# A change to a kernel

A Trainium2 kernel in Tile. Each change is traced through the code before it is run; then its result is given, and at the end why.

## The inputs

From the reference program:

~~~python
D_MODEL = 1024
BATCH = 1
SEQ = 512
DEPTH = 1
NSA_HEADS = 8
NSA_KV_GROUPS = 2
NSA_HEAD_DIM = 64
CMP_LEN = 32
CMP_STRIDE = 16
CMP_HIDDEN = 128
SLC_LEN = 64
N_SELECT = 16
WINDOW = 512
Q_BLOCK = 128
FORCE_SCORE = 1e4
HGRN_HEADS = 4
HGRN_KEY_DIM = 128
HGRN_VAL_DIM = 128
HGRN_CHUNK = 64
D_FF = -(-8 * D_MODEL // (3 * 256)) * 256
RMS_EPS = 1e-6
NSA_WIDTH = NSA_HEADS * NSA_HEAD_DIM
NSA_KV_WIDTH = NSA_KV_GROUPS * NSA_HEAD_DIM
HGRN_KEY_WIDTH = HGRN_HEADS * HGRN_KEY_DIM
HGRN_VAL_WIDTH = HGRN_HEADS * HGRN_VAL_DIM
MIX_WIDTH = NSA_WIDTH + HGRN_VAL_WIDTH
IN_SIZES = (NSA_WIDTH,) + (NSA_KV_WIDTH,) * 6 + (3 * NSA_HEADS, HGRN_KEY_WIDTH, HGRN_KEY_WIDTH, HGRN_VAL_WIDTH, HGRN_VAL_WIDTH)
IN_WIDTH = sum(IN_SIZES)
DEPTH_2 = 2
HEAD_DIM = 64
ROPE_THETA = 10000.0
BLOCK = 128
NORM_EPS = 1e-6
NEG_INF = -1e30
DA_HEADS = D_MODEL // (2 * HEAD_DIM)
DA_QK = DA_HEADS * 2 * HEAD_DIM
DA_V = DA_HEADS * 2 * HEAD_DIM
WINDOW_2 = 128
SW_HEADS = D_MODEL // HEAD_DIM
def setup_inputs(seed=0):
    out = dict(first_inputs(seed))
    for name, value in second_inputs(seed + 1).items():
        if name != "x":
            out[name + "_2"] = value
    return out
def setup_inputs(seed=0):
    import zlib
    import numpy as np
    out = dict(_drawn_inputs(seed))
    spreads = {}
    factors = {'norm_mix': 2.956,
     'q_norm': 8.0,
     'k_norm': 8.0,
     'hgrn_o_norm': 5.601,
     'norm_ffn': 3.302,
     'attn_norm_2': 3.063,
     'ffn_norm_2': 3.749,
     'da_q_norm_2': 6.359,
     'da_k_norm_2': 6.313,
     'da_subln_2': 4.28,
     'kv_norm_2': 8.0,
     'k_norm_2': 8.0,
     'sw_q_norm_2': 8.0,
     'sw_sinks_2': 195.788}
    for name, (base, spread) in spreads.items():
        noise = np.random.default_rng([zlib.crc32(name.encode()), seed]).standard_normal(out[name].shape)
        drawn = base * np.exp(spread * noise) if base else spread * noise
        out[name] = jnp.asarray(drawn.astype(out[name].dtype))
    for name, factor in factors.items():
        out[name] = (out[name] * factor).astype(out[name].dtype)
    return out
~~~

## The kernel

This version passes the check below. Parts that the changes do not touch are left out, as marked.

~~~python
import heapq
import math
from contextlib import ExitStack
import numpy as np
import concourse.bass as bass
import concourse.tile as tile
from concourse import mybir
F32 = mybir.dt.float32
F32R = mybir.dt.float32r
I32 = mybir.dt.int32
U8 = mybir.dt.uint8
AF = mybir.ActivationFunctionType
ALU = mybir.AluOpType
# ... lines 14 to 20 stand in the diff
PM_N = 6
L1 = [2.0]
# ... lines 23 to 28 left out
LIMIT = [5, 3, 3]
RATIO = [0.52, 1.0, 2.0, 0.8]
T = 512
NB = T // P
D = 1024
DT = D // P
FF = 2816
# ... lines 36 to 38 left out
C_Q, C_KC, C_KS, C_GATE, C_HQ, C_HF, C_HI, C_HG = 0, 512, 768, 1280, 1304, 1816, 2328, 2840
# ... lines 40 to 63 left out
class Weaver:
    def __init__(self):
        self.t = 0.0
        self.q = []
        self.n = 0
    def spawn(self, gen, delay=0.0):
        heapq.heappush(self.q, (self.t + delay, self.n, gen))
        self.n += 1
# ... lines 72 to 74 left out
        _, n, gen = heapq.heappop(self.q)
# ... lines 76 to 85 left out
    def run(self, gen):
        for _ in gen:
            self.due()
    def until(self, cond):
        while not cond():
            if not self.step():
                assert self.q
                self.idle()
    def weave(self, starts, limit, fills=(), ratio=0.0):
        live = [0]
# ... lines 96 to 123 left out
    def flush(self):
        while self.q:
            if not self.step():
                self.idle()
def seq(*gens):
    for g in gens:
        yield from g
def emit(ctx, tc, I, out, stop=None):
# ... lines 132 to 151 stand in the diff
    def tr(o, i):
# ... lines 153 to 187 stand in the diff
            a = g.kts[p0]
# ... lines 189 to 194 stand in the diff
            pi, o, n = subs[j]
# ... lines 196 to 208 stand in the diff
    def gemm(g, xs, evac):
        N, n = g.N, len(g.kts)
        def done(j, b):
# ... lines 212 to 218 stand in the diff
                k0 = p0
                for si, sk in grp:
                    h, l = need(si, si)
                    for j in range(nj):
                        for s in range(sk):
                            sl = slice(s * N + j * P, s * N + (j + 1) * P)
# ... lines 225 to 229 left out
        else:
            ps = [bank() for _ in range(NB)]
            for p0, grp in g.groups:
# ... lines 233 to 236 left out
                for tb in range(NB):
                    for s, w_ in enumerate(ws):
                        xh_, xl_ = xs(p0 + s)
                        tsl = slice(tb * P, (tb + 1) * P)
                        mm3(ps[tb][:, :N], (xh_[:, tsl], xl_[:, tsl]), w_, N, p0 + s == 0, p0 + s == n - 1)
# ... lines 242 to 287 stand in the diff
    for b in range(NB):
        nc.sync.dma_start(xt[b], x2[b * P:(b + 1) * P, :])
# ... lines 290 to 303 left out
    def add_rows(name, n, src=None):
# ... lines 305 to 319 left out
    def pcol(name, k=0, n=1):
        return pT[:, PR[name] + k:PR[name] + k + n]
    def bcast(ap, n):
        return bass.AP(tensor=ap.tensor, offset=ap.offset, ap=[[0, P], [1, n]])
    def rms_pow(o, ss, mul, n, eps=EPS):
        t_ = sm_.tile([P, n], F32, name="rp", tag=f"rp{n}")
# ... lines 326 to 336 stand in the diff
            k %= 4
            return h[:, k:k + n], l[:, k:k + n]
# ... lines 339 to 363 stand in the diff
            yield 3.0
            ps = bank()
            for b in range(NB):
                mmf(ps[:, b:b + 1], s.acc[:, b * P:(b + 1) * P], ones, 1)
# ... lines 368 to 390 stand in the diff
            yield from gemm(G[name, part, d0], lambda k: xs(4 * part + k), residual(d0, nm))
    def dump(stage):
# ... lines 393 to 398 stand in the diff
    ev_turn = [0]
    def evac_copy(dst, src):
        ev_turn[0] += 1
        if ev_turn[0] % 2:
            act.activation(dst, src, AF.Copy)
        else:
            dve.tensor_copy(dst, src)
    ss0 = xp.tile([P, NB], F32, name="ss0")
    for b in range(NB):
        for hf in range(2):
            ps = bank()
            for d in range(4):
                tr(ps[:, d * P:(d + 1) * P], xt[b][:, (hf * 4 + d) * P:(hf * 4 + d + 1) * P])
            evac_copy(xT[:, hf * 4:hf * 4 + 4, b * P:(b + 1) * P], ps.rearrange("p (d t) -> p d t", d=4))
# ... lines 413 to 419 stand in the diff
        split_act(nm.a[0], d, xT[:, d], pcol("norm_mix", d))
    for b in range(NB):
        junk = xinp.tile([P, D], F32, name="junk", tag="junk", bufs=1)
# ... lines 423 to 432 stand in the diff
    lbb = cp.tile([P, 4], F32, name="lbb")
    lt = cp.tile([P, 4], F32, name="lt")
    dve.tensor_sub(lt, pcol("hgrn_lb_logits", 0, 4), pcol("hgrn_lb_logits", 4, 4))
    act.activation(lt, lt, AF.Tanh, scale=0.5)
# ... lines 437 to 454 left out
    c1, c2 = 6.25, 0.033203125
# ... lines 456 to 460 left out
    act.activation(sinT, ang, AF.Sin)
# ... lines 462 to 468 stand in the diff
        act.activation(ev[0:64], tpv[0:64], AF.Copy)
# ... lines 470 to 473 left out
        ps = bank()
# ... lines 475 to 480 left out
    def transposed(pl, src, nb, bufs=3):
        tp = bank()
        for b in range(nb):
            tr(tp[:, b * P:(b + 1) * P], src[:, b * P:(b + 1) * P])
# ... lines 485 to 501 stand in the diff
        sq = npool.tile([P, NB, 8], F32, name="sq")
        nsq = npool.tile([P, NB, 8], F32, name="nsq")
        gates = npool.tile([P, NB, 8, 3], F32, name="gates")
        KC = npool.tile([P, 2, 32], F32, name="KC")
        VC = [npool.tile([P, 4, 64], F32, name=f"VC{g}") for g in range(2)]
# ... lines 507 to 513 stand in the diff
                act.activation(ct, ps[:, :256].rearrange("p (a d) -> p a d", a=4)[:, :, None, :]
                               .to_broadcast([P, 4, 2, 64]), AF.Copy, scale=nm.rc[:, tb:tb + 1])
# ... lines 516 to 532 left out
                if tb == NB - 1:
                    cmp_ready.append(1)
# ... lines 535 to 541 stand in the diff
                while not cmp_ready:
# ... lines 543 to 615 left out
            def k_chain():
# ... lines 617 to 627 left out
                for a in range(2):
                    for g in range(2):
                        tp = bank()
# ... lines 631 to 637 stand in the diff
                        dve.scalar_tensor_tensor(kl, tp, gk, kh.bitcast(F32), op0=ALU.mult, op1=ALU.subtract)
# ... lines 639 to 642 left out
            def ev_q(tb, ps):
# ... lines 644 to 652 left out
                pool.tensor_scalar(nsq[:, tb], sq[:, tb], -1.0, None, op0=ALU.mult)
                tp = bank()
# ... lines 655 to 669 stand in the diff
            def f(j, ps):
                h = h0 + j
                t_ = tpool.tile([P, T], F32, name="t1", tag="t1")
                dve.tensor_mul(t_, ps, nm.R)
                act.activation(t_, t_, AF.Tanh, scale=0.5)
                pool.tensor_scalar(fT[:, h], t_, lba[:, h:h + 1], lbb[:, h:h + 1], op0=ALU.mult, op1=ALU.add)
            return f
        def ev_hq(h0):
            def f(j, ps):
                h = h0 + j
                t_ = tpool.tile([P, T], F32, name="t1", tag="t1")
                u_ = tpool.tile([P, T], F32, name="t2", tag="t2", bufs=1)
                dve.tensor_mul(t_, ps, nm.R)
                act.activation(u_, t_, AF.Tanh, scale=0.5)
                dve.scalar_tensor_tensor(qT[:, h], u_, 1.0, t_, op0=ALU.add, op1=ALU.mult)
# ... lines 685 to 705 left out
            def finish():
                yield 3.0
                tp = bank()
                af = acc[0].rearrange("p h d -> p (h d)")
                for a in range(4):
                    tr(tp[:, a * P:(a + 1) * P], af[:, a * P:(a + 1) * P])
                tv = tp.rearrange("p (a t) -> p a t", a=4)
                o = qb * P
                mh, ml = mix.part(0, 4)
                act.activation(mh[:, :, o:o + P], tv, AF.Copy)
                dve.tensor_sub(ml[:, :, o:o + P], tv, mh[:, :, o:o + P].bitcast(F32))
# ... lines 717 to 723 left out
                pc = tpool.tile([P, 8, 32], F32, name="pc", tag="pc", bufs=2)
# ... lines 725 to 748 left out
                pm = tpool.tile([P, T], F32, name="pm", tag="pm", bufs=PM_N)
# ... lines 750 to 773 left out
        fill += [(always, lambda n_=n_, h0=h0, e=e: gemm(G[n_, h0], A, e(h0))) for h0 in (0, 2)
                 for n_, e in (("hf", ev_f), ("hq", ev_hq))]
        W.weave([u for qb in range(NB) for u in nsa_block(qb)], LIMIT[0], fill, RATIO[0])
# ... lines 777 to 783 stand in the diff
            u_ = gp.tile([P, 512], F32, name="t2", tag="t2", bufs=2)
            dve.tensor_scalar(t_, ps, nm.rc[:, tb:tb + 1], None, op0=ALU.mult)
# ... lines 786 to 788 left out
        def hgrn_head(h):
# ... lines 790 to 792 left out
            at = gp.tile([P, 10, P], F32, name="at", tag="at", bufs=3)
# ... lines 794 to 853 left out
            on = gp.tile([P, 512], F32, name="on", tag="on", bufs=2)
            for tb in range(NB):
                sl = slice(tb * P, (tb + 1) * P)
# ... lines 857 to 860 left out
            for tb in range(NB):
                tr(tp[:, tb * P:(tb + 1) * P], on[:, tb * P:(tb + 1) * P])
            split_act(mix, 4 + h, tp, og25)
# ... lines 864 to 934 stand in the diff
        C = pl.tile([P, NB, n, 64], F32, name=name + "C")
        S = pl.tile([P, NB, n, 64], F32, name=name + "S")
# ... lines 937 to 947 left out
    def norm_rope(pl, ps, n, nv, C, S, tb, rcs):
# ... lines 949 to 964 left out
        else:
            Cb, S1, S2 = C[:, tb, None], S[:, tb, None, :, 0:32], S[:, tb, None, :, 32:64]
# ... lines 967 to 971 left out
    def key_chain(pl, ps, nv, C, S, tb, rcs, K, done):
# ... lines 973 to 979 stand in the diff
        tp = bank()
        for i in range(4):
            tr(tp[:, i * P:(i + 1) * P], kd[:, i].rearrange("p a b -> p (a b)"))
        o = tb * P
        kh, kl = (k_[:, :, o:o + P] for k_ in K)
        tv = tp.rearrange("p (i t) -> p i t", i=4)
        act.activation(kh, tv, AF.Copy)
        dve.tensor_sub(kl, tv, kh.bitcast(F32))
        done.append(tb)
    def query_chain(pl, ps, nv, C, S, tb, rcs, Qs, sqs, qbufs):
        r_, ss = norm_rope(pl, ps, 4, nv, C, S, tb, rcs)
        s_ = pl.tile([P, 4], F32, name="sq", tag="sq", bufs=8)
        ns_ = pl.tile([P, 4], F32, name="nsq", tag="nsq", bufs=8)
        rms_pow(s_, ss, 1.0 / 64, 4)
        pool.tensor_scalar(s_, s_, 0.125, None, op0=ALU.mult)
        pool.tensor_scalar(ns_, s_, -1.0, None, op0=ALU.mult)
        sqs[tb] = (s_, ns_)
        yield LQ[0]
        tp = bank()
        for i in range(2):
            tr(tp[:, i * P:(i + 1) * P], r_[:, 2 * i:2 * i + 2].rearrange("p a b -> p (a b)"))
# ... lines 1001 to 1009 stand in the diff
            with ExitStack() as gt:
                tp_ = gt.enter_context(opened("datmp"))
# ... lines 1012 to 1017 left out
                CK, SK = rope_table(dp, "k", gk, 2)
# ... lines 1019 to 1027 left out
            dp = ds.enter_context(opened("da2"))
            class Group:
                pass
            def make(hg):
                g = Group()
                g.K, g.V, g.Q, g.s, g.kd, g.vd = None, None, [None] * NB, [None] * NB, [], []
                g.done = 0
# ... lines 1035 to 1044 stand in the diff
                    act.activation(g.V[:, tb], ps[:, :256], AF.Copy, scale=nm.rc[:, tb:tb + 1])
                    g.vd.append(tb)
# ... lines 1047 to 1049 left out
            def units(hg, g):
                def block(qb):
                    N = P * (qb + 1)
# ... lines 1053 to 1065 left out
                            pm = dp.tile([P, T], F32, name="pm", tag="pm", bufs=PM_DA)
# ... lines 1067 to 1097 left out
                        on = dp.tile([P, 256], F32, name="on", tag="u", bufs=2)
# ... lines 1099 to 1121 left out
            W.run(gs_[0].gemm())
            fill = [(lambda g=g: g == 1 or gs_[g - 2].done == NB, gs_[g].gemm) for g in range(1, 4)]
# ... lines 1124 to 1140 stand in the diff
            gk = dp.tile([P, 64], F32, name="gk")
            sink = dp.tile([P, 16], F32, name="sink")
            nc.scalar.dma_start(gk, bcast(I["k_norm_2"], 64))
            nc.scalar.dma_start(gq, bcast(I["sw_q_norm_2"], 64))
# ... lines 1145 to 1160 stand in the diff
                def ev_q(tb, ps):
# ... lines 1162 to 1168 stand in the diff
                    c0 = max(0, qb - 1) * P
                    nk = 1 if qb == 0 else 2
                    N = nk * P
                    st = {}
                    def start():
# ... lines 1174 to 1176 left out
                        st["den"] = den = sm_.tile([P, 4], F32, name="den", tag="den")
                        st["es"] = es = sm_.tile([P, 4], F32, name="es", tag="es")
                        mx = sm_.tile([P, 4], F32, name="mx4", tag="mx4")
                        nb = sm_.tile([P, 4], F32, name="nb4", tag="nb4")
                        sk = sink[:, hg * 4:hg * 4 + 4]
# ... lines 1182 to 1188 stand in the diff
                                yield 0.5
# ... lines 1190 to 1194 left out
                        for h in range(4):
                            act.activation(pms[h][:, :N], pms[h][:, :N], AF.Exp, bias=nb[:, h:h + 1],
                                           scale=sqt[:, h:h + 1], accum_out=den[:, h:h + 1])
# ... lines 1198 to 1213 left out
                        on = dp.tile([P, 4, 64], F32, name="on", tag="on", bufs=2)
# ... lines 1215 to 1229 left out
            W.run(q_gemm(0))
            fill = [(lambda g=g: g == 1 or done.count(g - 2) == NB, lambda g=g: q_gemm(g)) for g in range(1, 4)]
# ... lines 1232 to 1245 stand in the diff
        'attn_norm_2', 'ffn_norm_2', 'w_gate_up_2', 'w_down_2', 'da_w_qkv_2', 'da_q_norm_2', 'da_k_norm_2',
        'da_lambda_2', 'da_subln_2', 'da_w_o_2', 'kv_norm_2', 'w_kv_2', 'k_norm_2', 'sw_w_q_2', 'sw_q_norm_2',
# ... lines 1248 to 1265 left out
~~~

## The check

Each version is built for the chip and then run in the instruction-level simulator with its race detector on. The run must end, and the outputs must be finite and agree with the reference within bounds. A version can fail by a data race, a semaphore race, a deadlock, NaN or inf, wrong values, a read of memory that it has not written, or a refusal by the build. The simulator fills memory that was never written with NaN and refuses most reads of bytes that still belong to an earlier tile. Tile gives a tile its slot at its first write; tiles of one tag take their slots in the order in which the code first writes them, while other ready work may be reordered; a deadlock over slots is found when the kernel is built.

## Change 1, to the kernel above

~~~diff
--- before.py
+++ after.py
@@ -14,7 +14,9 @@
 AX = mybir.AxisListType
 PSUM = bass.MemoryType.PSUM
 P = 128
-RAW = 3
+RAW = 2
+SLOTS = 9
+KD = 1
 AHEAD = 3
 LO_POOL = [4]
 PM_DA = 4
@@ -132,20 +134,21 @@
     nc = tc.nc
     pe, act, dve, pool = nc.tensor, nc.scalar, nc.vector, nc.gpsimd
     W = Weaver()
-    def opened(name, bufs=1, space=None):
-        return tc.tile_pool(name=name, bufs=bufs, reuse_waits="tile", **({"space": space} if space is not None else {}))
+    def opened(name, bufs=1, space=None, side="left"):
+        if space is not None:
+            return tc.tile_pool(name=name, bufs=bufs, reuse_waits="tile", space=space)
+        return tc.tile_pool(name=name, bufs=bufs, reuse_waits="tile", side=side)
     cp = ctx.enter_context(opened("cp"))
     xp = ctx.enter_context(opened("xp"))
-    ap_ = ctx.enter_context(opened("actp", 12))
     wp = ctx.enter_context(opened("wp"))
     sm_ = ctx.enter_context(opened("small", 4))
     pp = ctx.enter_context(opened("pp", 8, PSUM))
     ctx.enter_context(tc.manual_schedule(engines={mybir.EngineType.PE}))
     def bank():
         return pp.tile([P, 512], F32, name="b", tag="b")
-    def mmr(o, l, r, n, start, stop):
+    def mmr(o, l, r, n, start, stop, **kw):
         W.t += max(0.109, n * 0.000423) if n >= 256 else 0.213
-        return pe.matmul(o, l, r, start=start, stop=stop)
+        return pe.matmul(o, l, r, start=start, stop=stop, **kw)
     def mmf(o, l, r, n, start=True, stop=True):
         W.t += max(0.215, n * 0.0017)
         return pe.matmul(o, l, r, start=start, stop=stop)
@@ -153,35 +156,44 @@
         W.t += 0.109
         k = i.shape[0]
         return pe.transpose(o, i, ident[:k, :k])
-    def mm3(o, a, b, n, first, last):
+    def mm3(o, a, b, n, first, last, **kw):
         (ah, al), (bh, bl) = a, b
-        mmr(o, ah, bh, n, first, False)
-        mmr(o, ah, bl, n, False, False)
-        mmr(o, al, bh, n, False, last)
+        mmr(o, ah, bh, n, first, False, **kw)
+        mmr(o, ah, bl, n, False, False, **kw)
+        mmr(o, al, bh, n, False, last, **kw)
     pieces, subs = [], []
     state = {"dma": 0, "split": 0, "lo": 0}
     parts = {}
+    OPERANDS = ("A11", "A12", "S2", "S1", "S3", "S4", "A22")
     class Gemm:
-        def __init__(s, w, segs, kts, stationary):
+        def __init__(s, w, segs, kts, kind):
             s.N = sum(n for _, n in segs)
-            s.w, s.segs, s.kts, s.stationary = w, segs, kts, stationary
+            s.w, s.segs, s.kts, s.kind = w, segs, kts, kind
             N, n = s.N, len(kts)
-            kpp = 1024 // N if N in (256, 512) else 2
+            s.groups = []
+            if kind == "s":
+                pieces.append((s, 0, n))
+                first = len(subs)
+                for o in OPERANDS:
+                    subs.append((len(pieces) - 1, o, n // 2 * P))
+                s.groups = [first + i for i in range(7)]
+                return
+            kpp = 2048 // N if N in (256, 512) else 4
             spp = max(1, 512 // N)
-            s.groups = []
             for p0 in range(0, n, kpp):
                 k = min(kpp, n - p0)
                 pieces.append((s, p0, k))
-                g = []
-                for s0 in range(0, k, spp):
-                    sk = min(spp, k - s0)
-                    subs.append((len(pieces) - 1, s0 * N, sk * N))
-                    g.append((len(subs) - 1, sk))
-                s.groups.append((p0, g))
+                for s0 in range(0, k, 2):
+                    g = []
+                    for s1 in range(s0, min(k, s0 + 2), spp):
+                        sk = min(spp, k - s1)
+                        subs.append((len(pieces) - 1, s1 * N, sk * N))
+                        g.append((len(subs) - 1, sk))
+                    s.groups.append((p0 + s0, g))
     def load(i):
         g, p0, k = pieces[i]
         N = g.N
-        raw = wp.tile([P, 1024], F32, name="raw", tag="raw", bufs=RAW)
+        raw = wp.tile([P, 2048], F32, name="raw", tag="raw", bufs=RAW)
         rv = raw[:, :k * N].rearrange("p (k n) -> p k n", n=N)
         o = 0
         for c0, cn in g.segs:
@@ -189,6 +201,20 @@
             nc.sync.dma_start(rv[:, :, o:o + cn], g.w[a * P:(a + k) * P, c0:c0 + cn].rearrange("(k p) n -> p k n", p=P))
             o += cn
         parts["raw", i] = raw
+    def operand(pi, name):
+        g, _, k = pieces[pi]
+        r = parts["raw", pi][:, :k * 256].rearrange("p (a j i m) -> p a j i m", j=2, i=2, m=P)
+        a11, a12, a21, a22 = (r[:, :, j, i, :] for i in range(2) for j in range(2))
+        if name == "A11":
+            t_ = wp.tile([P, 512], F32, name="S1", tag="S1", bufs=1)
+            parts["S1", pi] = t_[:, :k // 2 * P].rearrange("p (a m) -> p a m", m=P)
+            pool.tensor_add(parts["S1", pi], a21, a22)
+            pool.tensor_sub(a21, a11, a21)
+        if name == "A12":
+            pool.tensor_sub(a11, parts["S1", pi], a11)
+        if name == "S2":
+            pool.tensor_sub(a12, a12, a11)
+        return {"A11": a11, "A12": a12, "S2": a11, "S1": parts["S1", pi], "S3": a21, "S4": a12, "A22": a22}[name]
     def need(i, base):
         while state["split"] <= min(base + AHEAD, len(subs) - 1):
             j = state["split"]
@@ -196,13 +222,19 @@
             while state["dma"] <= min(pi + RAW - 1, len(pieces) - 1):
                 load(state["dma"])
                 state["dma"] += 1
-            src = parts["raw", pi][:, o:o + n]
             h = wp.tile([P, 512], F32R, name="wh", tag="wh", bufs=AHEAD + 1)
             l = wp.tile([P, 512], F32R, name="wl", tag="wl", bufs=AHEAD + 1)
-            act.activation(h[:, :n], src, AF.Copy)
-            state["lo"] += 1
-            eng = pool if state["lo"] % LO_POOL[0] == 0 else dve
-            eng.tensor_sub(l[:, :n], src, h[:, :n].bitcast(F32))
+            hv, lv = h[:, :n], l[:, :n]
+            if isinstance(o, str):
+                src = operand(pi, o)
+                hv, lv = (t_.rearrange("p (a m) -> p a m", m=P) for t_ in (hv, lv))
+                eng = dve
+            else:
+                src = parts["raw", pi][:, o:o + n]
+                state["lo"] += 1
+                eng = pool if state["lo"] % LO_POOL[0] == 0 else dve
+            act.activation(hv, src, AF.Copy)
+            eng.tensor_sub(lv, src, hv.bitcast(F32))
             parts[j] = (h, l)
             state["split"] += 1
         return parts[i]
@@ -212,7 +244,7 @@
             r = evac(j, b)
             if r is not None:
                 W.spawn(r, 0.0)
-        if g.stationary:
+        if g.kind == "w":
             nj = N // P
             ps = [bank() for _ in range(nj)]
             for p0, grp in g.groups:
@@ -242,46 +274,73 @@
                     if p0 + len(ws) == n:
                         done(tb, ps[tb])
                     yield 0
+    def gemm7(g, xs, evac):
+        X, Y, Z = bank(), bank(), bank()
+        nj = len(g.kts) // 2
+        plan = ((X, "B11", True, "p1"), (Y, "B21", True, "c11"), (X, "T2", False, "u2"), (Z, "T1", True, "p5"),
+                (X, "T3", False, "c22"), (Z, "B22", False, "c12"), (X, "T4", False, "c21"))
+        for si, (b, opn, first, event) in zip(g.groups, plan):
+            h, l = need(si, si)
+            for a in range(nj):
+                sl = slice(a * P, (a + 1) * P)
+                mm3(b[:, :256], (h[:, sl], l[:, sl]), xs(opn, a), 256, first and a == 0, a == nj - 1,
+                    skip_group_check=True)
+            evac(event, b[:, :256])
+            yield 0
     w_in, w_out = I["w_in"][0], I["w_out"][0]
     k8 = list(range(DT))
     G = {}
-    G["kc1"] = Gemm(w_in, [(C_KC, 256), (C_GATE, 24)], k8, False)
-    G["kv1"] = Gemm(w_in, [(C_KS, 512)], k8, False)
-    G["q1"] = Gemm(w_in, [(C_Q, 512)], k8, False)
-    G["hi"] = Gemm(w_in, [(C_HI, 512)], k8, False)
+    G["kc1"] = Gemm(w_in, [(C_KC, 256), (C_GATE, 24)], k8, "x")
+    G["kv1"] = Gemm(w_in, [(C_KS, 512)], k8, "x")
+    G["q1"] = Gemm(w_in, [(C_Q, 512)], k8, "x")
+    G["hi"] = Gemm(w_in, [(C_HI, 512)], k8, "x")
     for h0 in (0, 2):
-        G["hf", h0] = Gemm(w_in, [(C_HF + h0 * P, 256)], k8, True)
-        G["hq", h0] = Gemm(w_in, [(C_HQ + h0 * P, 256)], k8, True)
-    G["hg"] = Gemm(w_in, [(C_HG, 512)], k8, False)
+        G["hf", h0] = Gemm(w_in, [(C_HF + h0 * P, 256)], k8, "w")
+        G["hq", h0] = Gemm(w_in, [(C_HQ + h0 * P, 256)], k8, "w")
+    G["hg"] = Gemm(w_in, [(C_HG, 512)], k8, "x")
     def two_parts(name, w):
         for part in range(2):
             for d0 in range(0, DT, 2):
-                G[name, part, d0] = Gemm(w, [(d0 * P, 256)], list(range(4 * part, 4 * part + 4)), True)
-    CH = ((0, 4), (4, 8), (8, 11))
-    def ffn_plan(name, gu, dn, last=False):
+                G[name, part, d0] = Gemm(w, [(d0 * P, 256)], list(range(4 * part, 4 * part + 4)), "w")
+    CH = ((0, 2), (2, 5), (5, 8), (8, 11))
+    def ffn_order():
         for ci, (p0, p1) in enumerate(CH):
             for p_ in range(p0, p1):
-                G[name, "g", p_] = Gemm(gu, [(p_ * 256, 256)], k8, True)
-                G[name, "u", p_] = Gemm(gu, [(FF + p_ * 256, 256)], k8, True)
-            kts = list(range(2 * p0, 2 * p1))
-            for d0 in range(0, 2 if last else DT, 1 if last else 2):
-                G[name, "d", ci, d0] = Gemm(dn, [(d0 * 512, 512)] if last else [(d0 * P, 256)], kts, not last)
+                yield "g", p_
+                if p_ == p0 and ci:
+                    yield "d", ci - 1
+                yield "u", p_
+        yield "d", len(CH) - 1
+    def ffn_plan(name, gu, dn):
+        for what, i in ffn_order():
+            if what == "d":
+                for d0 in range(0, DT, 2):
+                    G[name, "d", i, d0] = Gemm(dn, [(d0 * P, 256)], list(range(2 * CH[i][0], 2 * CH[i][1])), "s")
+            else:
+                G[name, what, i] = Gemm(gu, [((FF if what == "u" else 0) + i * 256, 256)], k8, "s")
     two_parts("wo1", w_out)
     ffn_plan("f1", I["w_gate_up"][0], I["w_down"][0])
     wqkv = I["da_w_qkv_2"][0]
     for hg in range(4):
         for nme, off in (("k", 1024), ("q", 0), ("v", 2048)):
-            G["da" + nme, hg] = Gemm(wqkv, [(off + hg * 256, 256)], k8, False)
+            G["da" + nme, hg] = Gemm(wqkv, [(off + hg * 256, 256)], k8, "x")
     two_parts("wo2", I["da_w_o_2"][0])
     ffn_plan("f2", I["w_gate_up_2"][0], I["w_down_2"][0])
-    G["skv"] = Gemm(I["w_kv_2"], [(0, 512)], k8, False)
+    G["skv"] = Gemm(I["w_kv_2"], [(0, 512)], k8, "x")
     for hg in range(4):
-        G["sq", hg] = Gemm(I["sw_w_q_2"][0], [(hg * 256, 256)], k8, False)
+        G["sq", hg] = Gemm(I["sw_w_q_2"][0], [(hg * 256, 256)], k8, "x")
     two_parts("wo3", I["sw_w_o_2"][0])
-    ffn_plan("f3", I["w_gate_up_2"][1], I["w_down_2"][1], last=True)
+    ffn_plan("f3", I["w_gate_up_2"][1], I["w_down_2"][1])
     x2 = I["x"].rearrange("o t d -> (o t) d")
-    xin = ExitStack()
-    xinp = xin.enter_context(opened("xin"))
+    rights = []
+    def push(name):
+        st = ExitStack()
+        rights.append(st)
+        return st.enter_context(opened(name, side="right"))
+    def pop():
+        rights.pop().close()
+    inp = push("in1")
+    xinp = push("xin")
     xt = [xinp.tile([P, D], F32, name=f"xt{b}") for b in range(NB)]
     cf = cp.tile([P, 128 + 512 + 128 + 128 + 256 + 32], F32, name="cf")
     nc.scalar.dma_start(cf[:, 0:128], I["c_f32"][:, 0:128])
@@ -326,11 +385,12 @@
         dve.tensor_scalar(t_, ss, mul, eps, op0=ALU.mult, op1=ALU.add)
         pool.tensor_tensor(o, t_, mhalf[:, :n], op=ALU.pow)
     class Act:
-        def __init__(s):
+        def __init__(s, pl, bufs=4):
+            s.pl, s.bufs = pl, bufs
             s.t = [None, None]
         def half(s, i):
             if s.t[i] is None:
-                s.t[i] = [ap_.tile([P, DT // 2, T], F32R, name="ah", tag="a") for _ in range(2)]
+                s.t[i] = [s.pl.tile([P, DT // 2, T], F32R, name="ah", tag="a", bufs=s.bufs) for _ in range(2)]
             return s.t[i]
         def part(s, k, n=1):
             h, l = s.half(k // 4)
@@ -339,25 +399,52 @@
         def __call__(s, k):
             h, l = s.half(k // 4)
             return h[:, k % 4], l[:, k % 4]
+    class Act7:
+        SLOT = {"B11": 0, "B21": 1, "B22": 2, "T1": 3, "T2": 4, "T3": 5, "T4": 6}
+        def __init__(s, pl, n, tmp):
+            s.h, s.l = (pl.tile([P, n, 7 * 256], F32R, name="o7", tag="o7" + x, bufs=1) for x in "hl")
+            s.tmp = tmp
+        def build(s, a, e, o, eng):
+            t_ = s.tmp.tile([P, 4, 256], F32, name="T7", tag="T7", bufs=1)
+            b11, b12, b21, b22 = e[:, 0:256], e[:, 256:512], o[:, 0:256], o[:, 256:512]
+            def put(sl, src):
+                act.activation(s.h[:, a, sl], src, AF.Copy)
+                dve.tensor_sub(s.l[:, a, sl], src, s.h[:, a, sl].bitcast(F32))
+            put(slice(0, 256), b11)
+            put(slice(256, 768), o)
+            eng.tensor_sub(t_[:, 0], b12, b11)
+            eng.tensor_sub(t_[:, 1], b22, t_[:, 0])
+            eng.tensor_sub(t_[:, 2], b22, b12)
+            eng.tensor_sub(t_[:, 3], b21, t_[:, 1])
+            put(slice(768, 1792), t_.rearrange("p a t -> p (a t)"))
+        def __call__(s, name, a):
+            sl = slice(s.SLOT[name] * 256, s.SLOT[name] * 256 + 256)
+            return s.h[:, a, sl], s.l[:, a, sl]
     def split_act(a, d, src, gain):
         h, l = a(d)
         act.activation(h, src, AF.Copy, scale=gain)
         dve.scalar_tensor_tensor(l, src, gain, h.bitcast(F32), op0=ALU.mult, op1=ALU.subtract)
     xT = xp.tile([P, DT, T], F32, name="xT")
     class Norm:
-        def __init__(s, gains):
-            s.a = [Act() for _ in gains]
-            s.g = gains
-            s.rc = s.R = None
-            s.acc = None
+        def __init__(s, ops, gains, tmp, seven=False):
+            s.a, s.g, s.tmp, s.seven = ops, gains, tmp, seven
+            s.rc = s.R = s.acc = None
         def tile(s, d):
-            for a, g in zip(s.a, s.g):
-                split_act(a, d, xT[:, d], g[:, d:d + 1])
+            if s.seven:
+                t_ = s.tmp.tile([P, T], F32, name="ge", tag="ge", bufs=2)
+                act.activation(t_, xT[:, d], AF.Copy, scale=s.g[0][:, d:d + 1])
+                if d % 2 == 0:
+                    s.e = t_
+                else:
+                    s.a[0].build(d // 2, s.e, t_, dve if d == DT - 1 else pool)
+            else:
+                for a, g in zip(s.a, s.g):
+                    split_act(a, d, xT[:, d], g[:, d:d + 1])
             if d == 0:
-                s.acc = xp.tile([P, T], F32, name="acc", tag="acc", bufs=1)
+                s.acc = s.tmp.tile([P, T], F32, name="acc", tag="acc", bufs=1)
                 act.activation(s.acc, xT[:, d], AF.Square)
             else:
-                sq = xp.tile([P, T], F32, name="sq", tag="sq", bufs=1)
+                sq = s.tmp.tile([P, T], F32, name="sq", tag="sq", bufs=1)
                 act.activation(sq, xT[:, d], AF.Square)
                 (dve if d >= 6 else pool).tensor_add(s.acc, s.acc, sq)
         def finish(s):
@@ -368,23 +455,33 @@
             rc = xp.tile([P, NB], F32, name="rc", tag="rc", bufs=2)
             rms_pow(rc, ps[:, :NB], 1.0 / D, NB)
             s.rc = rc
-            yield 2.0
-            s.spread()
-        def spread(s):
+            if s.seven:
+                yield 2.0
+                s.spread(s.tmp)
+        def spread(s, pl):
             ps = bank()
             for b in range(NB):
                 mmf(ps[:, b * P:(b + 1) * P], s.rc[:, b:b + 1].to_broadcast([P, P]), ident, P)
-            R = xp.tile([P, T], F32, name="R", tag="R", bufs=1)
+            R = pl.tile([P, T], F32, name="R", tag="R", bufs=1)
             act.activation(R, ps, AF.Copy)
             s.R = R
         def ready(s):
-            W.until(lambda: s.R is not None)
+            W.until(lambda: s.rc is not None and (s.R is not None or not s.seven))
     def residual(d0, nm):
         def f(j, ps):
             d = d0 + j
             dve.tensor_add(xT[:, d], xT[:, d], ps)
             if nm is not None:
                 nm.tile(d)
+        return f
+    def residual7(d0, nm):
+        e, o = xT[:, d0], xT[:, d0 + 1]
+        half = {"p1": e[:, :256], "c11": e[:, :256], "u2": e[:, 256:], "p5": o[:, 256:], "c22": o[:, 256:],
+                "c12": e[:, 256:], "c21": o[:, :256]}
+        def f(event, ps):
+            dve.tensor_add(half[event], half[event], ps)
+            if nm is not None and event in ("c12", "c21"):
+                nm.tile(d0 + (event == "c21"))
         return f
     def out_proj(name, xs, part, nm=None):
         for d0 in range(0, DT, 2):
@@ -393,6 +490,8 @@
         if stop != stage:
             return False
         W.flush()
+        while rights:
+            pop()
         for d in range(DT):
             nc.sync.dma_start(out[d * P:(d + 1) * P, :], xT[:, d])
         return True
@@ -413,7 +512,7 @@
     tp = bank()
     tr(tp[:, :P], prow)
     dve.tensor_copy(pT, tp[:, :P])
-    nm = Norm([pcol("norm_mix", 0, 8)])
+    nm = Norm([Act(inp)], [pcol("norm_mix", 0, 8)], None)
     need(0, 0)
     nc.scalar.dma_start(cf[:, 128:], I["c_f32"][:, 128:])
     for d in range(DT):
@@ -423,10 +522,6 @@
         act.activation(junk, xt[b], AF.Square, accum_out=ss0[:, b:b + 1])
     nm.rc = xp.tile([P, NB], F32, name="rc", tag="rc", bufs=2)
     rms_pow(nm.rc, ss0, 1.0 / D, NB)
-    def first_R():
-        yield 20.0
-        nm.spread()
-    W.spawn(first_R())
     gqk = cp.tile([P, 3], F32, name="gqk")
     dve.tensor_scalar(gqk, pcol("k_norm", 0, 3), pcol("q_norm"), None, op0=ALU.mult)
     lba = cp.tile([P, 4], F32, name="lba")
@@ -462,7 +557,7 @@
     act.activation(kk, ang, AF.Abs)
     pool.tensor_scalar(kk, kk, -1.0, float(np.float32(math.pi / 2)), op0=ALU.mult, op1=ALU.add)
     act.activation(cosT, kk, AF.Sin)
-    xin.close()
+    pop()
     def stack_q(Qt, tpv):
         v = Qt.rearrange("p (a b) t -> p a b t", b=2)
         ev, od = v[:, :, 0, :], v[:, :, 1, :]
@@ -485,17 +580,24 @@
         pt = pl.tile([P, 512], F32, name="PT", tag="PT", bufs=bufs)
         evac_copy(pt[:, :nb * P], tp[:, :nb * P])
         return pt
-    mix = Act()
     A = nm.a[0]
-    fq = [None, None]
+    ms = ExitStack()
+    slots = ms.enter_context(opened("slots"))
+    def slot(shape, name, dtype=F32):
+        return slots.tile(shape, dtype, name=name, tag="a", bufs=SLOTS)
+    mix = Act(slots, SLOTS)
     with ExitStack() as ns:
         npool = ns.enter_context(opened("np"))
+        def first_R():
+            yield 20.0
+            nm.spread(npool)
+        W.spawn(first_R())
         vtok = npool.tile([P, NB, 2, 2, 64], F32, name="vtok")
         KS, KHL = {}, []
         Q, QQ = [None] * NB, []
         lev = cp.tile([P, 8, P], U8, name="lev")
         def load_levels():
-            levf = ap_.tile([P, 1024], F32, name="levf", tag="a")
+            levf = slot([P, 1024], "levf")
             nc.sync.dma_start(levf, I["c_lev"])
             yield 8.0
             pool.tensor_copy(lev.rearrange("p l n -> p (l n)"), levf)
@@ -507,7 +609,7 @@
         with ExitStack() as gs:
             gp = gs.enter_context(opened("gk"))
             gc_ = gs.enter_context(opened("gc"))
-            XXt = ap_.tile([P, 2, 2, T], F32, name="XX", tag="a")
+            XXt = slot([P, 2, 2, T], "XX")
             XX = [XXt[:, kv] for kv in range(2)]
             def ev_c(tb, ps):
                 ct = gc_.tile([P, 4, 2, 64], F32, name="ct", tag="ct", bufs=2)
@@ -535,7 +637,7 @@
             cmp_ready = []
             def compress(kv, w1, w2):
                 w1v = I[w1][0].rearrange("(c p) n -> p c n", p=P)
-                rv = ap_.tile([P, 16, P], F32, name="w1t", tag="a")
+                rv = slot([P, 16, P], "w1t")
                 nc.sync.dma_start(rv, w1v)
                 w2t = gc_.tile([P, 64], F32, name="w2t", tag="w2t", bufs=2)
                 nc.scalar.dma_start(w2t, I[w2][0])
@@ -631,7 +733,7 @@
                         for tb in range(NB):
                             tr(tp[:, tb * P:(tb + 1) * P], kdup[:, tb * 4 + a * 2 + g].rearrange("p a b -> p (a b)"))
                         if not KHL:
-                            KHL.extend(ap_.tile([P, 4, T], F32R, name="K", tag="a") for _ in range(2))
+                            KHL.extend(slot([P, 4, T], "K", F32R) for _ in range(2))
                         kh, kl = (k_[:, 2 * a + g] for k_ in KHL)
                         gk = gqk[:, 1 + a:2 + a]
                         act.activation(kh, tp, AF.Copy, scale=gk)
@@ -655,15 +757,15 @@
                 for p_ in range(4):
                     tr(tp[:, p_ * P:(p_ + 1) * P], qt[:, 2 * p_:2 * p_ + 2].rearrange("p h d -> p (h d)"))
                 if tb % 2 == 0:
-                    QQ.append(ap_.tile([P, 2, 8, P], F32R, name="QQ", tag="a"))
+                    QQ.append(slot([P, 2, 8, P], "QQ", F32R))
                 Q[tb] = QQ[tb // 2][:, tb % 2]
                 stack_q(Q[tb], tp.rearrange("p (a t) -> p a t", a=4))
             W.run(gemm(G["q1"], A, ev_q))
             W.until(lambda: (1, 1) in KS and Q[3] is not None and len(cmp_done) == 2)
         tpool = ns.enter_context(opened("tp", 2))
-        fT = ap_.tile([P, 4, T], F32, name="fT", tag="a")
-        qT = ap_.tile([P, 4, T], F32, name="qT", tag="a")
-        hv = ap_.tile([P, NB, 512], F32, name="hv", tag="a")
+        fT = slot([P, 4, T], "fT")
+        qT = slot([P, 4, T], "qT")
+        hv = slot([P, NB, 512], "hv")
         def ev_hi(tb, ps):
             act.activation(hv[:, tb], ps, AF.Copy, scale=nm.rc[:, tb:tb + 1])
         def ev_f(h0):
@@ -777,7 +879,7 @@
         W.flush()
     with ExitStack() as gs:
         gp = gs.enter_context(opened("hg"))
-        sg = ap_.tile([P, NB, 512], F32, name="sg", tag="a")
+        sg = slot([P, NB, 512], "sg")
         n_hg = []
         def ev_hg(tb, ps):
             t_ = gp.tile([P, 512], F32, name="t1", tag="t1", bufs=2)
@@ -864,71 +966,95 @@
         fill = [(always, lambda: gemm(G["hg"], A, ev_hg)), (always, lambda: out_proj("wo1", mix, 0))]
         W.weave([lambda h=h: hgrn_head(h) for h in range(4)], 2, fill, RATIO[1])
         W.flush()
-    nm2 = Norm([pcol("norm_ffn", 0, 8)])
+    def ffn_norm(gain):
+        pop()
+        pl = push("fin")
+        return Norm([Act7(pl, DT // 2, pl)], [gain], pl, True)
+    nm2 = ffn_norm(pcol("norm_ffn", 0, 8))
     W.run(out_proj("wo1", mix, 1, nm2))
     W.spawn(nm2.finish())
+    ms.close()
     if dump("mix"):
         return
-    def ffn(name, nm, next_nm, last=False):
+    def ffn(name, nm, make_next):
         A = nm.a[0]
+        nxt = None
         with ExitStack() as fs:
-            fp = fs.enter_context(opened("ffn", 2))
-            if last:
-                xtk = [ap_.tile([P, 2, D], F32, name="xtok", tag="a") for _ in range(2)]
-                xtok = [xtk[b // 2][:, b % 2] for b in range(NB)]
-                def to_tokens():
-                    for b in range(NB):
-                        for half in range(2):
-                            yield 6.0
-                            ps = bank()
-                            for d in range(4):
-                                tr(ps[:, d * P:(d + 1) * P], xT[:, half * 4 + d, b * P:(b + 1) * P])
-                            evac_copy(xtok[b][:, half * 512:half * 512 + 512], ps)
-                W.spawn(to_tokens())
-            nxt = None
-            for ci, (p0, p1) in enumerate(CH):
-                H, HT = [], []
-                fin = ci == len(CH) - 1
-                for p_ in range(p0, p1):
-                    t2s = []
-                    def ev_g(j, ps):
-                        nm.ready()
-                        t1 = fp.tile([P, T], F32, name="t1", tag="t1")
-                        th = fp.tile([P, T], F32, name="th", tag="th")
-                        dve.tensor_mul(t1, ps, nm.R)
-                        act.activation(th, t1, AF.Tanh, scale=0.5)
-                        t2 = fp.tile([P, T], F32, name="t2", tag="t2")
-                        dve.scalar_tensor_tensor(t2, th, 1.0, t1, op0=ALU.add, op1=ALU.mult)
-                        pool.tensor_mul(t2, t2, nm.R)
-                        t2s.append(t2)
-                    def ev_u(j, ps):
-                        u = fp.tile([P, T], F32, name="u", tag="u")
-                        dve.tensor_mul(u, ps, t2s[j])
-                        if len(H) % 4 == 0:
-                            HT.append([ap_.tile([P, 4, T], F32R, name="hid", tag="a") for _ in range(2)])
-                        hh, hl = (t_[:, len(H) % 4] for t_ in HT[-1])
-                        act.activation(hh, u, AF.Copy, scale=0.5)
-                        dve.scalar_tensor_tensor(hl, u, 0.5, hh.bitcast(F32), op0=ALU.mult, op1=ALU.subtract)
-                        H.append((hh, hl))
-                    W.run(gemm(G[name, "g", p_], A, ev_g))
-                    W.run(gemm(G[name, "u", p_], A, ev_u))
-                hs_ = lambda k: H[k]
-                if not last:
-                    nxt = Norm(next_nm) if fin else None
+            hp = fs.enter_context(opened("hid"))
+            fp = fs.enter_context(opened("ffn"))
+            ctile = lambda: fp.tile([P, T], F32, name="c", tag="c", bufs=6)
+            gate = [None, None]
+            H = [None]
+            def tiles(post):
+                st = {}
+                def f(event, ps):
+                    if event in ("p1", "u2", "p5"):
+                        st[event] = fp.tile([P, 256], F32, name="pc", tag="pc", bufs=4)
+                        act.activation(st[event], ps, AF.Copy)
+                    elif event == "c11":
+                        st["c1"] = ctile()
+                        dve.tensor_add(st["c1"][:, :256], ps, st["p1"])
+                    elif event == "c22":
+                        st["c2"] = ctile()
+                        dve.tensor_add(st["c2"][:, 256:], ps, st["p5"])
+                    elif event == "c12":
+                        dve.tensor_add(st["c1"][:, 256:], ps, st["u2"])
+                        post(0, st["c1"])
+                    else:
+                        act.activation(st["c2"][:, :256], ps, AF.Copy)
+                        post(1, st["c2"])
+                return f
+            def ev_g(j, c):
+                nm.ready()
+                dve.tensor_mul(c, c, nm.R)
+                act.activation(c, c, AF.Silu)
+                pool.tensor_mul(c, c, nm.R)
+                gate[j] = c
+            def ev_u(p_):
+                u = []
+                def f(j, c):
+                    dve.tensor_mul(c, c, gate[j])
+                    u.append(c)
+                    if j:
+                        H[0].build(p_, *u, pool)
+                return f
+            def to_tokens(d0):
+                yield 2.0
+                xo = fp.tile([P, NB, 256], F32, name="xo", tag="xo", bufs=2)
+                for b0 in range(0, NB, 2):
+                    ps = bank()
+                    for b in range(2):
+                        for j in range(2):
+                            tr(ps[:, b * 256 + j * P:b * 256 + (j + 1) * P], xT[:, d0 + j, (b0 + b) * P:(b0 + b + 1) * P])
+                    evac_copy(xo[:, b0:b0 + 2], ps.rearrange("p (b n) -> p b n", b=2))
+                nc.sync.dma_start(out[:, d0 * P:(d0 + 2) * P].rearrange("(b p) n -> p b n", p=P), xo)
+            for what, i in ffn_order():
+                if what == "g":
+                    W.run(gemm7(G[name, "g", i], A, tiles(ev_g)))
+                elif what == "u":
+                    ci = [c for c, (p0, p1) in enumerate(CH) if p0 <= i < p1][0]
+                    if i == CH[ci][0]:
+                        H[0] = Act7(hp, 3, fp)
+                    W.run(gemm7(G[name, "u", i], A, tiles(ev_u(i - CH[ci][0]))))
+                else:
+                    fin = i == len(CH) - 1
+                    if fin:
+                        pop()
+                        if make_next:
+                            nxt = make_next()
                     for d0 in range(0, DT, 2):
-                        W.run(gemm(G[name, "d", ci, d0], hs_, residual(d0, nxt)))
-                    if fin:
-                        W.spawn(nxt.finish())
-                else:
-                    for c in range(2):
-                        def ev_o(tb, ps):
-                            xs = xtok[tb][:, c * 512:c * 512 + 512]
-                            dve.tensor_add(xs, xs, ps)
-                            if fin:
-                                nc.sync.dma_start(out[tb * P:(tb + 1) * P, c * 512:c * 512 + 512], xs)
-                        W.run(gemm(G[name, "d", ci, c], hs_, ev_o))
-            return nxt
-    nm3 = ffn("f1", nm2, [pcol("attn_norm_2", 0, 8)])
+                        W.run(gemm7(G[name, "d", i, d0], H[0], residual7(d0, nxt)))
+                        if fin and not make_next:
+                            W.spawn(to_tokens(d0))
+            if nxt is not None:
+                W.spawn(nxt.finish())
+            else:
+                W.flush()
+        return nxt
+    def da_norm():
+        pl = push("dain")
+        return Norm([Act(pl)], [pcol("attn_norm_2", 0, 8)], pl)
+    nm3 = ffn("f1", nm2, da_norm)
     if dump("ffn1"):
         return
     def rope_table(pl, name, gain, n):
@@ -973,7 +1099,7 @@
         r_, ss = norm_rope(pl, ps, 4, nv, C, S, tb, rcs)
         rk = sm_.tile([P, 4], F32, name="rk", tag="rk")
         rms_pow(rk, ss, 1.0 / 64, 4)
-        kd = pl.tile([P, 4, 2, 64], F32, name="kd", tag="kd", bufs=2)
+        kd = pl.tile([P, 4, 2, 64], F32, name="kd", tag="kd", bufs=KD)
         dve.tensor_mul(kd, r_[:, :, None, :].to_broadcast([P, 4, 2, 64]),
                        rk[:, :, None, None].to_broadcast([P, 4, 2, 64]))
         yield LK[0]
@@ -1001,9 +1127,10 @@
         Qt = pl.tile([P, 4, P], F32R, name="Q", tag="Q", bufs=qbufs)
         stack_q(Qt, tp[:, :256].rearrange("p (a t) -> p a t", a=2))
         Qs[tb] = Qt
-    def da_layer(nm, next_nm):
+    def da_layer(nm, gain):
         A = nm.a[0]
-        oT = Act()
+        outer = ExitStack()
+        oT = Act(outer.enter_context(opened("oT")))
         with ExitStack() as ds:
             dp = ds.enter_context(opened("da"))
             nlam = dp.tile([P, 1], F32, name="nlam")
@@ -1035,10 +1162,10 @@
                 def ev_k(tb, ps):
                     nm.ready()
                     if g.K is None:
-                        g.K = [ap_.tile([P, 4, T], F32R, name="K", tag="a") for p_ in "hl"]
+                        g.K = [dp.tile([P, 4, T], F32R, name="K", tag="K", bufs=4) for p_ in "hl"]
                     return key_chain(dp, ps[:, :256], 2, CK, SK, tb, nm.rc[:, tb:tb + 1], g.K, g.kd)
                 def ev_q(tb, ps):
-                    return query_chain(dp, ps[:, :256], 2, CQ, SQ, tb, nm.rc[:, tb:tb + 1], g.Q, g.s, 5)
+                    return query_chain(dp, ps[:, :256], 2, CQ, SQ, tb, nm.rc[:, tb:tb + 1], g.Q, g.s, 4)
                 def ev_v(tb, ps):
                     if g.V is None:
                         g.V = dp.tile([P, NB, 256], F32, name="V", tag="V", bufs=2)
@@ -1124,17 +1251,24 @@
             fill.append((lambda: gs_[1].done == NB, lambda: out_proj("wo2", oT, 0)))
             W.weave([u for hg in range(4) for u in units(hg, gs_[hg])], LIMIT[1], fill, RATIO[2])
             W.flush()
-        nxt = Norm(next_nm)
+        nxt = ffn_norm(gain)
         W.run(out_proj("wo2", oT, 1, nxt))
         W.spawn(nxt.finish())
+        outer.close()
         return nxt
-    nm4 = da_layer(nm3, [pcol("ffn_norm_2", 0, 8)])
+    nm4 = da_layer(nm3, pcol("ffn_norm_2", 0, 8))
     if dump("da"):
         return
-    nm5 = ffn("f2", nm4, [pcol("kv_norm_2", 0, 8), pcol("attn_norm_2", 8, 8)])
+    def swa_norm():
+        qp = push("qin")
+        pl = push("kvin")
+        return Norm([Act(pl), Act(qp)], [pcol("kv_norm_2", 0, 8), pcol("attn_norm_2", 8, 8)], pl)
+    nm5 = ffn("f2", nm4, swa_norm)
     if dump("ffn2"):
         return
-    def swa_layer(nm, next_nm):
+    def swa_layer(nm, gain):
+        outer = ExitStack()
+        oT = Act(outer.enter_context(opened("oT")))
         with ExitStack() as ds:
             dp = ds.enter_context(opened("swa"))
             gq = dp.tile([P, 64], F32, name="gq")
@@ -1145,16 +1279,18 @@
             nc.scalar.dma_start(sink, bcast(I["sw_sinks_2"], 16))
             CK, SK = rope_table(dp, "k", gk, 1)
             CQ, SQ = rope_table(dp, "q", gq, 1)
+            ks = ExitStack()
+            kp = ks.enter_context(opened("swk"))
             K = []
             V = dp.tile([P, NB, 4, 64], F32, name="V")
             kd = []
             def ev_kv(tb, ps):
                 nm.ready()
                 if not K:
-                    K.extend(ap_.tile([P, 4, T], F32R, name="K", tag="a") for p_ in "hl")
+                    K.extend(dp.tile([P, 4, T], F32R, name="K" + p_) for p_ in "hl")
                 act.activation(V[:, tb].rearrange("p g d -> p (g d)"), ps[:, 256:512], AF.Copy,
                                scale=nm.rc[:, tb:tb + 1])
-                return key_chain(dp, ps[:, :256], 1, CK, SK, tb, nm.rc[:, tb:tb + 1], K, kd)
+                return key_chain(kp, ps[:, :256], 1, CK, SK, tb, nm.rc[:, tb:tb + 1], K, kd)
             Qs = [[None] * NB for _ in range(4)]
             sqs = [[None] * NB for _ in range(4)]
             def q_gemm(hg):
@@ -1162,7 +1298,10 @@
                     return query_chain(dp, ps[:, :256], 1, CQ, SQ, tb, nm.rc[:, tb:tb + 1], Qs[hg], sqs[hg], 8)
                 return gemm(G["sq", hg], nm.a[1], ev_q)
             W.run(gemm(G["skv"], nm.a[0], ev_kv))
-            oT = Act()
+            W.until(lambda: len(kd) == NB)
+            ks.close()
+            pop()
+            dp = ds.enter_context(opened("swb"))
             done = []
             def units(hg):
                 def block(qb):
@@ -1182,7 +1321,7 @@
                         pms = []
                         for h in range(4):
                             sp = scores(Qs[hg][qb][:, h], K[0][:, hg], K[1][:, hg], c0, 256)
-                            pm = dp.tile([P, 256], F32, name="pm", tag="pm", bufs=8)
+                            pm = dp.tile([P, 256], F32, name="pm", tag="pm", bufs=4 * LIMIT[2])
                             masked_max(pm[:, :N], sp[:, :N], smask[:, 256 - N:], mx[:, h:h + 1])
                             pms.append(pm)
                             if h == 1:
@@ -1232,14 +1371,15 @@
             fill.append((lambda: done.count(1) == NB, lambda: out_proj("wo3", oT, 0)))
             W.weave([u for hg in range(4) for u in units(hg)], LIMIT[2], fill, RATIO[3])
             W.flush()
-        nxt = Norm(next_nm)
+        nxt = ffn_norm(gain)
         W.run(out_proj("wo3", oT, 1, nxt))
         W.spawn(nxt.finish())
+        outer.close()
         return nxt
-    nm6 = swa_layer(nm5, [pcol("ffn_norm_2", 8, 8)])
+    nm6 = swa_layer(nm5, pcol("ffn_norm_2", 8, 8))
     if dump("swa"):
         return
-    ffn("f3", nm6, None, last=True)
+    ffn("f3", nm6, None)
     W.flush()
 _INS = ['x', 'norm_mix', 'w_in', 'q_norm', 'k_norm', 'cmp_pos_k', 'cmp_pos_v', 'cmp_k_w1', 'cmp_k_w2', 'cmp_v_w1',
         'cmp_v_w2', 'hgrn_lb_logits', 'hgrn_o_norm', 'w_out', 'norm_ffn', 'w_gate_up', 'w_down', 'positions_2',
~~~

### Trace

1. Hunks in order.
- Constants: `RAW` 3→2, new `SLOTS=9`, `KD=1`.
- Pools: `opened` gains `side`; `actp` goes.
- `mmr`/`mm3` pass keywords. `Gemm` gains kinds "s", "w", "x"; `raw` becomes [P,2048].
- `operand` forms weight sums in place in `raw`, with one `S1` tile. `need` splits them.
- `gemm7` runs seven products in banks X, Y, Z. `CH` and the FFN order change.
- A right-hand pool stack appears (`in1`, `xin`, `fin`, `dain`, `qin`, `kvin`).
- `Act7`, `residual7` and `Norm` with `seven`; `R`, `acc`, `sq` leave `xp`.
- Layer 1 moves to `slots`. The FFN is rewritten with `Silu` and `to_tokens`.
- DA: `K` in `dp`, Q bufs 5→4, `kd` bufs 2→1. SWA: `swk`, then `swb`.

2. Weight views. `r[:, :, j, i, :]` with i outer gives a11=(i0,j0), a12=(i0,j1), a21=(i1,j0), a22=(i1,j1), where i is the output tile and j the odd or even k tile.
At "A11": S1=a21+a22, a21 becomes A11−A21=S3, and a11 is still A11.
At "A12": a11 becomes S1−A11=S2, and a12 is untouched.
At "S2": a12 becomes A12−S2=S4, and a11 is returned.
Later subs return S1, S3 in a21, S4 in a12, and A22. Each overwrite follows the other reads of the old value in program order, and Tile tracks that write-after-read.

3. Activation sums. In `build`, t0=B12−B11=T1, t1=B22−T1=T2, t2=B22−B12=T3, t3=B21−T2=T4. They fill columns 768..1791, which match `SLOT` 3..6. `put(slice(256, 768), o)` gives B21 and B22. All seven ranges are written before use.

4. Products by hand.
X=A11·B11 ("p1"); Y=A12·B21 ("c11"); X+=S2·T2 ("u2"); Z=S1·T1 ("p5"); X+=S3·T3 ("c22"); Z+=S4·B22 ("c12"); X+=A22·T4 ("c21").
C11=p1+Y. C12=u2+Z(final). C22=X(after S3)+p5. C21=X(final), where the sign of T4 makes the last term an addition.
Term by term: A11B11+S2T2+S3T3+A22T4 is A21B11+A22B21, as wanted. `tiles` adds exactly these pairs.
`residual7` adds p1 and c11 to e[:256], u2 and c12 to e[256:], p5 and c22 to o[256:], and c21 to o[:256]. `nm.tile` runs at c12 (e complete) and c21 (o complete).

5. PSUM bits. Does a later start clear a live sum? `first and a == 0` is true only for the opening matmul of X, Y and Z, each in its own bank. The Trainium skill's PSUM page gives a start the whole 2 KiB bank, so sharing would be fatal; nothing shares. The evacuations between products only read the bank, and the hardware allows a synchronised read of a partial sum. X continues on set bits.

6. Piece sizes. "s" with 8 k tiles gives 8·256=2048 columns, exactly `raw`; each sub is 4·128=512, exactly `wh`. Down chunks have 4 or 6 k tiles, so nj is 2 or 3.
"x" with N=512: kpp 4, groups of two one-tile subs. N=280: kpp 4, 1120 columns. N=256: kpp 8, one two-tile sub per group. `p0+len(ws)==n` is met at 8 in all of them.

7. Prefetch slots. `need(si, si)` splits up to si+3, so four `wh` slots hold si..si+3, and the matmuls of si−1 are already emitted. Loading piece pi+1 needs the slot of pi−1, all of whose splits precede sub 0 of pi. `S1` with one slot: its last reader is sub 3 of its piece, and the next writer is sub 0 of a later one.

8. FFN order. `ffn_order` drives both the plan and the execution, so sub numbers agree: g0 u0 g1 u1 g2 d0 u2 ... d3. `H[0]` is replaced at u2 after d0 has been issued. The new tile's one slot waits for d0's readers, which are earlier on PE. At d3 `H[0]` has 3 pairs and kts has 6 tiles.
Live `c` tiles: two gates and two u's, within six. `pc` has at most three useful at once, within four.

9. FFN arithmetic. Formerly 2·g·sigmoid(g) was halved later; now `Silu` gives g·sigmoid(g) and no 0.5 remains. The two factors of R stay, one for the gate and one for the up projection. `nm.ready()` at c12 waits for `R`, which `finish` writes for `seven`. DVE adds take one PSUM input each; pool takes none from PSUM.

10. Right stack. in1, xin → pop xin → `ffn_norm` pops in1 after `W.flush`, pushes fin → at the last down product fin pops (`A` and `R` have no later reader) → dain → popped for fin → qin, kvin → kvin popped after `len(kd) == NB` → qin popped for fin → popped in f3. Every pop meets the intended pool. DA and SWA leave `R` unset, and `ready` tests only `rc` there. Layer 1's `R` is in `np`, whose printed readers `ev_f` and `ev_hq` run before `np` closes.

11. Space. Before wo1 part 1: slots 9·8192=73728. fin is 2·28672 (`o7`) + 4096 (T7) + 4096 (ge) + 6144 (acc, sq, R) = 71680. `wp` is 16384+2048+16384=34816; xT is 16384. The sum is 196608, or 192 KiB, against about 208 KiB usable; 16 KiB is left for `cp` and `small`. The largest printed `cp` tiles are 4736 and 1024 bytes, so it plausibly fits, but left-out tiles prevent a full sum.
In the FFN: 71680+43008 (hid)+28672 (ffn)=143360, which is 2048 less.
DA: dain 36 KiB, oT 32, K 32 against 96 before; `wp` +6, `xp` −6, Q −2, `kd` −2. Net change is zero.
Layer 1: in1 and slots 104 against 96, `wp` +6, `xp` −6, `R` in `np` +2: about 10 KiB more, against an unseen base.

12. `kd` with one slot. Chain 1 writes `kd` only after chain 0's transposes. Those precede chain 1's transposes on PE, and none of them waits for chain 1. The same shape existed at depth two with four chains, so the wait is longer but not circular by itself.

13. DA Q with four slots. Q of tb in group 1 waits for block tb of group 0, while its `tp` bank is held. The "x" gemm of V can hold four banks too. If all four `tp` banks were held, scores would starve. That needs every group 1 query chain issued before block 0 of group 0 finishes; the K gemm precedes the Q gemm in the fill and block 0 is the smallest. The block order and delays are in left-out lines, so this stays a risk and not a finding.

14. Layer 1 slots: formerly 12 less four for `A` left eight; now nine. SWA: `K` and `V` are in `swa`, `kd` in `swk` closes after the last chain, and `ev_q` then takes `swb`. `outer` opens before and closes after `ds`, so the left order holds.

15. Output. `to_tokens` reads xT tiles after both halves are final, puts (b, j) at b·256+j·128, and stores rows b·128+p. `W.flush()` runs before `fp` closes. All of `out` is covered by four pairs of tiles.

16. Weighing. The algebra, bits, orders and lifetimes close. What remains is space in layer 1 and bank pressure in DA, neither shown to fail. The riskiest new access is X continuing after its mid-sum reads, closed as far as the bits go by `first and a == 0` with its own bank. A pass is forecast.

Verdict before the run: it passes the check (chance of passing: 73 in 100).

### Result

The version passed the check.

## Why change 1 passed

A near version deadlocked:

~~~text
DeadlockException: Deadlock detected!
Tile raw_18830 (needed by I-18831, InstDMACopy from kernel.py::201) is waiting for a slot of tag 'raw' (without tag= or offset=, a tile's tag is its name) of pool 'wp' (bufs=2); all of that tag's slots are held by raw_17966, raw_18160.
Tile pm_18305 (needed by I-18306, InstCustomDveAnt from kernel.py::574) is waiting for a slot of tag 'pm' (without tag= or offset=, a tile's tag is its name) of pool 'swb' (bufs=8); all of that tag's slots are held by pm_18223, pm_18228, pm_18237, pm_18242, pm_18263, pm_18268, pm_18282, pm_18287.
[cut]
~~~

From that version to this one:

~~~diff
--- before.py
+++ after.py
@@ -1322,5 +1322,5 @@
                         for h in range(4):
                             sp = scores(Qs[hg][qb][:, h], K[0][:, hg], K[1][:, hg], c0, 256)
-                            pm = dp.tile([P, 256], F32, name="pm", tag="pm", bufs=8)
+                            pm = dp.tile([P, 256], F32, name="pm", tag="pm", bufs=4 * LIMIT[2])
                             masked_max(pm[:, :N], sp[:, :N], smask[:, 256 - N:], mx[:, h:h + 1])
                             pms.append(pm)
~~~

The easiest place to break is the SWA softmax. `W.weave(..., LIMIT[2], ...)` is given `LIMIT[2]` = 3, likely the number of blocks in flight, and each block appends four `pm` tiles to `pms`. That is 12 tiles, which `bufs=4 * LIMIT[2]` supplies.

The near version had `bufs=8`. Its message shows all eight slots of tag `pm` in pool `swb` held and `pm_18305` waiting, so a ninth tile of masked scores had no slot; which block it belongs to is not printed. PE runs in the kernel's own order under `manual_schedule`. Likely the PE work that would free an older block's tiles stood behind work that needed the new tile. The message prints only part of the cycle.

The two `raw` slots, held by `raw_17966` and `raw_18160`, belong to the weight stream. Their splits need `wh` and `wl` slots that PE matmuls free, so a stopped PE likely stops them too. The only differing line is the `pm` one, so `raw` with two slots is not the fault by itself.

The starting kernel also had `bufs=8` with limit 3 and passed. No printed line protected it; likely its different gemm grouping and pacing gave another PE order (not run separately). The deciding rule comes from the code and the message: where the fixed PE order likely puts the PE work that would free an older block's tiles behind work that needs the new tile, the tag needs a slot for every tile that blocks in flight hold.

On a chip. No chip run of this version is shown, and a pass in the simulator leaves that open.

The trace in hindsight. The forecast was right, but the deciding risk was never examined. Step 1 omits the `pm` hunk, and step 14 treats SWA only through `K`, `V`, `kd` and pool order; the test of 4 × 3 = 12 tiles against 12 slots is missing. The recounts hold: 196608 bytes before `wo1` part 1, 143360 in the FFN, and the seven-product algebra. Step 13 rested on left-out lines and a guess about pacing, and step 11 on an unseen base. The pass settles both for this build: the space fitted and the DA banks did not lock. Step 13 looked for the right kind of cycle, in the wrong layer.

To carry over. When a change alters gemm grouping or pacing around interleaved blocks with a fixed PE order, count the tiles of each tag one block holds, multiply by the weave limit, and compare with `bufs`, even where the old count passed.
